# A change to a kernel

A Trainium2 kernel in raw Bass. Each change is traced through the code before it is run; then its result is given, and at the end why.

## The inputs

From the reference program:

~~~python
D_MODEL = 1024
BATCH = 1
SEQ = 512
DEPTH = 1
HEAD_DIM = 64
ROPE_THETA = 10000.0
EPS = 1e-6
ATTN_SCALE = HEAD_DIM ** -0.5
Q_BLOCK = 128
DSA_HEADS = 8
DSA_Q_RANK = 256
DSA_KV_RANK = 128
IDX_HEADS = 8
IDX_DIM = 64
IDX_SCALE = IDX_HEADS ** -0.5 * IDX_DIM ** -0.5
DSA_TOPK_MAX = 256
NSA_HEADS = 8
NSA_KV_HEADS = 2
NSA_GROUP = NSA_HEADS // NSA_KV_HEADS
CMP_BLOCK = 32
CMP_STRIDE = 16
SLC_BLOCK = 64
SLC_COUNT = 16
WINDOW = 512
FORCE_BONUS = 1e4
MIX_WIDTH = DSA_HEADS * HEAD_DIM + NSA_HEADS * HEAD_DIM
IN_SIZES = (DSA_Q_RANK, DSA_KV_RANK, IDX_DIM, IDX_HEADS,
            NSA_HEADS * HEAD_DIM, 3 * 2 * NSA_KV_HEADS * HEAD_DIM, NSA_HEADS * 3)
IN_WIDTH = sum(IN_SIZES)
MEM_LEN = 256
XATTN_HEADS = 4
XATTN_HEAD_DIM = 128
D_FF = 4 * D_MODEL
GRID_W = 64
CTX_LEN = 256
N_ADA = 6
HG_HEADS = 8
HG_DK = 128
HG_DV = 128
HG_CHUNK = 64
CONV_CH = 1024
CONV_K = 31
ATT_HEADS = 8
ATT_KV_HEADS = 4
ATT_GROUP = ATT_HEADS // ATT_KV_HEADS
HEAD_DIM_2 = 128
PEER_HEADS = 8
def setup_inputs(seed=0):
    out = dict(first_inputs(seed))
    for name, value in second_inputs(seed + 1).items():
        if name != "x":
            out[name + "_2"] = value
    return out
def setup_inputs(seed=0):
    import zlib
    import numpy as np
    out = dict(_drawn_inputs(seed))
    spreads = {}
    factors = {'dsa_ckv_g': 4.19,
     'dsa_qn_g': 6.202,
     'dsa_kn_g': 6.979,
     'nsa_qn_g': 6.222,
     'nsa_kn_g': 5.336,
     'norm2_g': 7.792,
     'mem_norm_g': 5.128,
     'xq_norm_g': 7.234,
     'xk_norm_g': 7.205,
     'norm3_g': 4.834,
     'conv_b_2': 60.778,
     'conv_ln_g_2': 19.187,
     'conv_ln_b_2': 19.49,
     'att_qn_g_2': 11.268}
    for name, (base, spread) in spreads.items():
        noise = np.random.default_rng([zlib.crc32(name.encode()), seed]).standard_normal(out[name].shape)
        drawn = base * np.exp(spread * noise) if base else spread * noise
        out[name] = __import__('jax').numpy.asarray(drawn.astype(out[name].dtype))
    for name, factor in factors.items():
        out[name] = (out[name] * factor).astype(out[name].dtype)
    return out
~~~

## The kernel

This version passes the check below. Parts that the changes do not touch are left out, as marked.

~~~python
from contextlib import ExitStack
import numpy as np
import concourse.bass as bass
from concourse import mybir
F32 = mybir.dt.float32
U32 = mybir.dt.uint32
U8 = mybir.dt.uint8
ALU = mybir.AluOpType
ACT = mybir.ActivationFunctionType
AX = mybir.AxisListType.X
EPS = 1e-6
NEG = -1.0e30
# ... lines 13 to 29 left out
class Panel:
    pass
def build(nc, d, out):
    ctx = ExitStack()
    with ctx:
# ... lines 35 to 37 left out
        A = ctx.enter_context(nc.sbuf_tensor("arena", [128, NF], F32))
        LM = ctx.enter_context(nc.sbuf_tensor("lmask", [128, 15 * 128], U8))
        PS = ctx.enter_context(nc.psum_tensor("ps", [128, 8, 512], F32))
        ENG = ("pe", "act", "dve", "pool")
        es = {e: sem("s_" + e) for e in ENG}
        cnt = {e: 0 for e in ENG}
        q = {e: [] for e in ENG + ("sp",)}
        pend = {e: [] for e in ENG}
# ... lines 46 to 77 left out
        def now(*ens):
            return [(es[e], cnt[e]) for e in (ens or ENG) if cnt[e]]
        def barrier():
            for e in ENG:
                pend[e] = pend[e] + [t for o, t in zip(ENG, [(es[o], cnt[o]) for o in ENG]) if t[1] and (o != e or e == "pe")]
# ... lines 83 to 88 stand in the diff
            def run(e):
                for w, v in ts:
                    e.wait_ge(w, v)
                e.dma_start(dst, src).then_inc(s, 16)
            q[en].append(run)
            return (s, 16)
        def panel(src, n):
            i = len(panels)
# ... lines 97 to 103 stand in the diff
                    w, v = panels[i - NSLOT].done
# ... lines 105 to 110 stand in the diff
            o = top[0]
            top[0] += n
            assert top[0] <= NF, top[0]
            return A[:, o:o + n]
        RING = take(NSLOT * 4096)
        X = take(4096).rearrange("p (i n) -> p i n", i=4)
        HTf = take(4096)
        HT = HTf.rearrange("p (k n) -> p k n", k=8)
        CTf = take(2048)
        CT = CTf.rearrange("p (k n) -> p k n", k=8)
# ... lines 121 to 123 left out
        SC = take(16).rearrange("p (k r) -> p k r", r=2)
        MODf = take(32)
        MOD = MODf.rearrange("p (f r) -> p f r", r=2)
        BASE = top[0]
        def cs(n):
            o, w = CST[n]
            return CS[:, o:o + w]
        def pr(n, i=0, w=None):
            o, ww = PAR[n]
            return PR[:, o + i:o + (ww if w is None else i + w)]
        ID = cs("id")
        def bc(ap, n):
            return ap.unsqueeze(2).broadcast_to([ap.shape[0], ap.shape[1], n])
        def rep(ap, n):
            return ap.unsqueeze(1).broadcast_to([ap.shape[0], n, ap.shape[1]])
        free = [None] * 8
        turn = {}
        def bank(*which):
            which = which or tuple(range(8))
            k = turn.get(which, 0)
            turn[which] = k + 1
            return which[k % len(which)]
        def mm(ps, lhsT, rhs, *after, start=True, stop=True, inc=None):
            return op("pe", lambda e: e.matmul(ps, lhsT, rhs, start=start, stop=stop), *after,
                      inc=stop if inc is None else inc)
        def tp(ps, src, *after, inc=False):
            return op("pe", lambda e: e.transpose(ps, src, ID[0:src.shape[0], 0:src.shape[0]]), *after, inc=inc)
        def act(o, i, f, *after, **kw):
            return op("act", lambda e: e.activation(o, i, f, **kw), *after)
        def ts(o, i, s1, s2, o0, o1, *after, en="dve"):
            if o1 is None:
                return op(en, lambda e: e.tensor_scalar(o, i, s1, None, o0), *after)
            return op(en, lambda e: e.tensor_scalar(o, i, s1, s2, o0, o1), *after)
        def tt(o, a, b, f, *after, en="dve"):
            return op(en, lambda e: e.tensor_tensor(o, a, b, f), *after)
        def stt(o, a, s, b, f0, f1, *after):
            return op("dve", lambda e: e.scalar_tensor_tensor(out=o, in0=a, scalar=s, in1=b, op0=f0, op1=f1), *after)
        def red(o, i, f, *after, **kw):
            return op("dve", lambda e: e.tensor_reduce(o, i, AX, f, **kw), *after)
        def cp(en, o, i, *after):
            if en == "act":
                return act(o, i, ACT.Copy, *after)
            return op(en, lambda e: e.tensor_copy(o, i), *after)
# ... lines 167 to 172 left out
        def rstd(o, ss, n, *after):
            t = ts(o, ss, 1.0 / n, EPS, ALU.mult, ALU.add, *after)
            w = o.shape[-1]
            return op("pool", lambda e: e.tensor_tensor(o, o, MH[0:o.shape[0], 0:w], ALU.pow), t)
        def norm_t(src, nt, g, dst, xn, st, *after):
            for i in range(nt):
                t = act(xn[:, i, :], src[:, i, :], ACT.Square, *after, accum_out=st[:, i:i + 1])
            t = rstd(st[:, 4:4 + nt], st[:, 0:nt], 1024, t)
            for i in range(nt):
                t = ts(xn[:, i, :], src[:, i, :], st[:, 4 + i:5 + i], None, ALU.mult, None, t)
            return trans(xn, nt, dst, t, g=g)
# ... lines 184 to 196 left out
        def mm_tok(hT, nk, w, n, nt, evac, *after, banks=(), p=None, i0=0):
            for i in range(nt):
                b = bank(*banks)
                for k in range(nk):
                    t = mm(PS[:, b, 0:n], hT[:, k, (i0 + i) * 128:(i0 + i + 1) * 128], w[:, k, :], after, free[b],
                           start=k == 0, stop=k == nk - 1)
                free[b] = evac(i, PS[:, b, 0:n], t)
            return t
# ... lines 205 to 211 left out
            return t
# ... lines 213 to 229 stand in the diff
                x = sb[j % len(sb)][:, 0:u["S"]]
                z["x"], z["r"] = x, r
                if u["mask"] is not None:
# ... lines 233 to 235 left out
                    src = x
                else:
                    t = red(r[:, 0:1], z["ps"], ALU.max, z["s"], sbr[j % len(sb)])
                    src = z["ps"]
# ... lines 240 to 255 left out
            def pv(j):
                u, z = units[j], st[j]
                b = bank(6, 7)
                dv = u["v"][0].shape[-1]
                for a, v in enumerate(u["v"]):
                    t = mm(PS[:, b, 0:dv], z["p"][:, a * 128:(a + 1) * 128], v, z["t"], free[b], start=a == 0,
                           stop=a == len(u["v"]) - 1)
                ptr[j % len(pt)] = t
# ... lines 264 to 278 stand in the diff
            return p.ap.rearrange("p (k n) -> p k n", k=k)
        def heads(ap, w):
            return ap.rearrange("p (h d) -> p h d", d=w)
        top[0] = BASE
        PJf = take(7040)
        PJ = PJf.rearrange("p (i n) -> p i n", i=4)
        Tf = take(9216)
        T = Tf.rearrange("p (h t) -> p h t", h=18)
# ... lines 287 to 300 stand in the diff
        l_lat = load(LAT, d["w_lat"])
        ROWD = nc.dram_tensor("ada_rows", (8, 512), F32, kind="Internal").ap()
        s_row = [sem("s_row0"), sem("s_row1")]
        def ada_steps():
# ... lines 305 to 307 left out
            for c in range(12):
# ... lines 309 to 322 left out
                else:
                    def put(e, c=c, o=o, t2=t2):
                        e.wait_ge(*t2)
                        e.dma_start(ROWD[c - 4:c - 3, :], o[0:1, :]).then_inc(s_row[c % 2], 16)
                    q["act"].append(put)
                yield
        ada = ada_steps()
        def drain(g, n):
            for _ in range(n):
                if next(g, 0) == 0:
                    return
# ... lines 334 to 337 left out
        for c in range(4):
# ... lines 339 to 344 stand in the diff
        KC = take(64).rearrange("p (g n) -> p g n", g=2)
        BV = take(512).rearrange("p (g n) -> p g n", g=2)
        GT = take(96).rearrange("p (i n) -> p i n", i=4)
        WI = take(32).rearrange("p (i n) -> p i n", i=4)
# ... lines 349 to 354 left out
        CK = HTf[:, 1024:1536].rearrange("p (k n) -> p k n", k=1)
# ... lines 356 to 379 left out
        t_q = trans(PJ[:, :, 256:384], 4, CK, t_c, g=pr("ckv"), nk=1)
# ... lines 381 to 409 left out
        t_n = latent_rstd(0, latent(0))
        for i in range(4):
            RI, t = RIS[i % 2], t_n
# ... lines 413 to 419 stand in the diff
            tt(V, V, bc(r30, 64), ALU.mult)
# ... lines 421 to 440 left out
        barrier()
# ... lines 442 to 444 left out
        top[0] = U1
        KB = take(1024).rearrange("p (l n) -> p l n", l=32)
# ... lines 447 to 451 left out
        for src, dst, pe in ((KT, KB, pr("pe", 0, 32)), (VT, VB1, pr("pe", 32, 32))):
            zero(dst[:, :, 31:32])
            tt(dst[:, 0:16, 0:31], src[:, 0:496].rearrange("p (n l) -> p l n", l=16), bc(pe[:, 0:16], 31), ALU.add, t_kv)
# ... lines 455 to 460 stand in the diff
            t_k = mm(PS[0:32, b, 0:128], KB[:, l, :], pk.ap[:, l * 128:(l + 1) * 128], pk.tok, t, free[b], start=l == 0, stop=l == 31)
        pk.done = t_k
        free[b] = cp("act", KCT[0:32, :], PS[0:32, b, 0:128], t_k)
        pv_ = panel(d["w_cmp"][1], 4096)
        b = bank()
        for l in range(32):
# ... lines 467 to 472 stand in the diff
                t = cp("dve", BV[32 * r:32 * r + 32, g, 64 * r:64 * r + 64], PS[32 * r:32 * r + 32, b, 64 * g:64 * g + 64], t_v)
        free[b] = t
# ... lines 475 to 488 left out
        for g in range(2):
            b = bank()
            t1 = tp(PS[:, b, 0:32], KC2[0:32, 128 * g:128 * g + 128], t, free[b], inc=True)
            free[b] = cp("act", KC[:, g, :], PS[:, b, 0:32], t1)
# ... lines 493 to 534 stand in the diff
                for _ in range(16):
# ... lines 536 to 552 stand in the diff
            t_p = act(SC_, SC_, ACT.Exp, t, scale=SCALE)
# ... lines 554 to 564 left out
            yield
# ... lines 566 to 638 stand in the diff
            return now("dve")
        def to(buf):
# ... lines 641 to 670 stand in the diff
                return ts(OX[:, qt, 128 * h:128 * h + 128], ps, ri, None, ALU.mult, None, t)
            return f
        softmax_units([dict(q=QXT[:, h, 128 * qt:128 * qt + 128], k=KXT[:, h, :], S=256, mask=None, scale=128 ** -0.5, ev="act",
                            v=[VX[:, a, 128 * h:128 * h + 128] for a in range(2)], out=o_x(qt, h))
                       for qt in range(4) for h in range(4)], SB, PT, RW)
# ... lines 676 to 692 stand in the diff
                t = act(o, ps, ACT.Relu, t)
# ... lines 694 to 696 left out
        for c in range(8):
# ... lines 698 to 706 stand in the diff
                    for k in range(8):
                        t = mm(PS[:, b, :], AT[:, 8 * kk + k, 128 * i:128 * i + 128], w[:, k, :], p.tok, t_a, free[b],
                               start=kk == 0 and k == 0, stop=kk == 3 and k == 7, inc=k == 7)
# ... lines 710 to 716 stand in the diff
        def spill(e):
            for s, v in n_x:
                e.wait_ge(s, v)
            e.dma_start(XS, X.rearrange("p i n -> p (i n)")).then_inc(s_spill, 16)
# ... lines 721 to 738 stand in the diff
        OT = X.rearrange("p i n -> p (i n)").rearrange("p (k n) -> p k n", k=8)
        LNT = -87.33654475055310898
        ASIDE = [12, 13, 10, 11] + list(range(18, 24))
        NA = len(ASIDE)
        GD = nc.dram_tensor("aside", (NA, 128, 2048), F32, kind="Internal").ap()
        s_gd = [sem(f"s_gd{j}") for j in range(NA)]
# ... lines 745 to 768 left out
        aside = aside_units()
        CVD = nc.dram_tensor("conv", (128, 4096), F32, kind="Internal").ap()
        s_cv = [sem(f"s_cv{k}") for k in range(8)]
        late = []
        def taps(o):
# ... lines 774 to 785 left out
            for k in range(8):
# ... lines 787 to 801 left out
                (late if k > 4 else q["pool"]).append(put)
# ... lines 803 to 812 stand in the diff
            TFo = top[0]
            TF = take(2048)
            KDT = [take(512) for _ in range(2)]
            STt = take(4096).rearrange("p (d h c v) -> p d h c v", d=2, h=4, c=4)
            EL = take(64)
            Z = top[0]
            assert Z + 5184 <= NF - 1024, (Z + 5184, NF)
            KFc, KBc, BFc, BBc = [take(1024) for _ in range(4)]
            Vc = take(1024).rearrange("p (i n) -> p i n", i=2)
            top[0] = Z
            PTf = take(1024)
# ... lines 824 to 847 stand in the diff
            p.done = mm_feat(HT, 8, w3(p, 8), 4, 512, e_q, p.tok)
            for j, kk, zz, kkc, zzc in ((2, KF, BF, KFc, BFc), (4, KBk, BB, KBc, BBc)):
# ... lines 850 to 902 stand in the diff
                    rk[h % 2] = t
                    for a, c in enumerate(order):
                        ps = PS[:, b, 128 * c:128 * c + 128]
                        e1 = el[:, nc_ * h + c:nc_ * h + c + 1]
# ... lines 907 to 912 left out
# ... lines 913 to 924 stand in the diff
            for hp in range(2):
# ... lines 926 to 975 left out
                for dr, kk, bb_ in ((0, kf2, bf2), (1, kb2, bb2)):
                    for w in (64, 32, 16, 8, 4, 2, 1):
                        W = WL[lv % 4]
# ... lines 979 to 990 left out
                W = WL[0]
# ... lines 992 to 1009 left out
            barrier()
# ... lines 1011 to 1019 left out
# ... lines 1020 to 1026 stand in the diff
        W1 = top[0]
# ... lines 1028 to 1034 left out
        ST = take(64)
# ... lines 1036 to 1038 left out
        def merge(br, src, wname, sg, hook=None, dep=None):
# ... lines 1040 to 1102 left out
        def more_norm():
            drain(norm, 1)
        for j, buf in ((16, KA), (17, VA)):
# ... lines 1106 to 1108 left out
        drain(norm, 10 ** 6)
# ... lines 1110 to 1138 left out
        def more_prep():
            q_made.append(1)
            drain(prep, 1)
# ... lines 1142 to 1144 left out
        merge(1, CV, "w_cv", (SGf, OTf[:, 0:2048]), lambda: drain(prep, 4), ts_[-1])
        drain(prep, 10 ** 6)
        barrier()
# ... lines 1148 to 1150 left out
        barrier()
        SB = [QAf[:, 768 * j:768 * j + 768] for j in range(3)]
        PT = [KAf[:, 768 * j:768 * j + 768] for j in range(2)]
# ... lines 1154 to 1162 left out
        barrier()
        top[0] = W1
# ... lines 1165 to 1172 left out
        ST = take(64)
# ... lines 1174 to 1177 left out
        barrier()
# ... lines 1179 to 1184 left out
        barrier()
# ... lines 1186 to 1189 left out
        def layer_norm(x, tmp, g, b, st, o=None):
# ... lines 1191 to 1198 left out
        po = [panel(d["w_o2"][c], 4096) for c in range(2)]
# ... lines 1200 to 1220 left out
        barrier()
        top[0] = W2 + 256
# ... lines 1223 to 1228 left out
        def query(c):
            def e_p(a, ps, t):
                r = cp("act", qp(4 * c + a), ps, t)
                if c:
                    drain(chosen, 8)
# ... lines 1234 to 1324 left out
        def gather(tab, i, j):
# ... lines 1326 to 1331 left out
            op("pool", lambda e: e.indirect_dma_start(GB[k], None, tab, bass.IndirectOffsetOnAxis(ap=idx, axis=0))
               .then_inc(s_gb[k], 16), gb_free[k], t_sel[i, j // 16], inc=False)
# ... lines 1334 to 1337 left out
        def weigh(i, j0):
            c = slice(j0, j0 + BL)
            x, w, y = DOT[i % 2][:, c], WG[i % 2][:, c], T3[:, 0:BL]
            tt(y, x, x, ALU.mult)
            ts(y, y, 0.044715, 1.0, ALU.mult, ALU.add)
            t = tt(y, y, x, ALU.mult)
            t = act(y, y, ACT.Sigmoid, t, scale=2.0 * 0.7978845608028654)
            tt(w, x, GS[i][:, c], ALU.mult, now("pe"))
            return tt(w, w, y, ALU.mult, t)
# ... lines 1347 to 1395 left out
        for (tab, i, j), (k, t) in ahead(seq):
# ... lines 1397 to 1400 left out
            else:
                t1 = add_row(i, j, k, t, t_w[i, j // BL])
                if j == 127:
                    drain(finish(i, t1), 10 ** 6)
# ... lines 1405 to 1450 left out
    cm = np.zeros((128, 512), f)
# ... lines 1452 to 1528 left out
~~~

## The check

Each version is built for the chip and then run in the instruction-level simulator with its race detector on. The run must end, and the outputs must be finite and agree with the reference within bounds. A version can fail by a data race, a semaphore race, a deadlock, NaN or inf, wrong values, a read of memory that it has not written, or a refusal by the build. The simulator fills memory that was never written with NaN and refuses most reads of bytes that still belong to an earlier tile. The race detector takes semaphore waits and drains, with what follows from them, as order. Queue order serves between TensorE's matmuls and transposes, except in the row-tile case below; on another engine it does not order a compute instruction's write after an earlier compute instruction's read, whatever the distance. It also counts as data races, when nothing orders them, two engines on one PSUM bank and 32-partition quadrant, reads included; two matmuls from different row tiles of one tiling mode into one bank and quadrant; and two Pool instructions in which different Q7 cores both read or both write the same 16 partitions, the cores being counted from each operand's start partition. A wait on an engine's compute instruction covers its earlier compute instructions. Most reads of SBUF or PSUM bytes last written under another tensor's name are refused, padding included.

## Change 1, to the kernel above

~~~diff
--- before.py
+++ after.py
@@ -83,6 +83,7 @@
         NSLOT = 3
         slot_sem = [sem(f"s_w{i}") for i in range(NSLOT)]
         panels = []
+        loads = [0] * NSLOT
         def load(dst, src, *after, en="sp"):
             s = sem(f"s_l{len(q[en])}{en}")
             ts = list(flat(after))
@@ -97,7 +98,8 @@
             p = Panel()
             p.done = None
             p.ap = RING[:, (i % NSLOT) * 4096:(i % NSLOT) * 4096 + n]
-            p.tok = (slot_sem[i % NSLOT], 16 * (i // NSLOT + 1))
+            loads[i % NSLOT] += 1
+            p.tok = (slot_sem[i % NSLOT], 16 * loads[i % NSLOT])
             panels.append(p)
             def run(e):
                 if i >= NSLOT:
@@ -105,6 +107,14 @@
                     e.wait_ge(w, v)
                 e.dma_start(p.ap, src).then_inc(slot_sem[i % NSLOT], 16)
             q["sp"].append(run)
+            return p
+        def scratch():
+            i = len(panels)
+            p = Panel()
+            p.done = None
+            p.ap = RING[:, (i % NSLOT) * 4096:(i % NSLOT) * 4096 + 4096]
+            p.tok = panels[i - NSLOT].done
+            panels.append(p)
             return p
         top = [0]
         def take(n):
@@ -213,17 +223,18 @@
         def softmax_units(units, sb, pt, rows, hook=None):
             n = len(units)
             st = [dict() for _ in range(n)]
+            deep = all(u["S"] <= 512 for u in units)
             ptr = [None] * len(pt)
             sbr = [None] * len(sb)
             def qk(j):
                 u, z = units[j], st[j]
-                b = 2 * (j % 2)
+                b = j % 4 if deep else 2 * (j % 2)
                 z["b"] = b
                 S = u["S"]
                 for c in range(0, S, 512):
                     w = min(512, S - c)
                     z["s"] = mm(PS[:, b + c // 512, 0:w], u["q"], u["k"][:, c:c + w], u.get("dep"), free[b])
-                z["ps"] = PS[:, b:b + 2, :].rearrange("p a n -> p (a n)")[:, 0:S]
+                z["ps"] = PS[:, b:b + 1 + (not deep), :].rearrange("p a n -> p (a n)")[:, 0:S]
             def sm(j):
                 u, z = units[j], st[j]
                 r = rows[j % 4]
@@ -264,15 +275,16 @@
                 r = z["r"]
                 op("dve", lambda e: e.reciprocal(r[:, 3:4], r[:, 2:3]), z["e"])
                 free[b] = u["out"](PS[:, b, 0:dv], r[:, 3:4], t)
-            for j in range(n + 2):
+            lag = 2 if deep else 1
+            for j in range(n + lag + 1):
                 if j < n:
                     qk(j)
-                if 0 <= j - 1 < n:
-                    tr(j - 1)
+                if 0 <= j - lag < n:
+                    tr(j - lag)
                 if j < n:
                     sm(j)
-                if 0 <= j - 2 < n:
-                    pv(j - 2)
+                if 0 <= j - lag - 1 < n:
+                    pv(j - lag - 1)
                 if hook:
                     hook(j)
         def w3(p, k):
@@ -287,14 +299,16 @@
         U0 = top[0]
         XN = take(4096).rearrange("p (i n) -> p i n", i=4)
         ST = take(64)
-        l_x = load(X, d["x"].rearrange("a (i p) n -> p (a i) n", p=128))
+        l_x = [load(X[:, i, :], d["x"][0, 128 * i:128 * i + 128, :]) for i in range(4)]
         l_p = load(PR, d["par"])
         l_c = load(CS, d["cst"])
-        LMF = take(1920)
-        l_m = load(LMF, d["lm"])
         zero(MH, en="pool", v=-0.5)
-        cp("pool", LM[:, :], LMF, l_m)
-        t_h = norm_t(X, 4, pr("n1"), HT, XN, ST, l_x, l_c, l_p)
+        for i in range(4):
+            t = act(XN[:, i, :], X[:, i, :], ACT.Square, l_x[i], accum_out=ST[:, i:i + 1])
+        t = rstd(ST[:, 4:8], ST[:, 0:4], 1024, t)
+        for i in range(4):
+            t = ts(XN[:, i, :], X[:, i, :], ST[:, 4 + i:5 + i], None, ALU.mult, None, t)
+        t_h = trans(XN, 4, HT, t, l_c, l_p, g=pr("n1"))
         top[0] = U0 + 7232
         LAT = take(2176)
         RB = take(1024)
@@ -339,6 +353,9 @@
             n = 512 if c < 3 else 224
             p = panel(d["w_in"][c] if c < 3 else d["w_in_b"], 8 * n)
             p.done = mm_tok(HT, 8, w3(p, 8), n, 4, to_proj(512 * c, n), p.tok, t_h)
+        top[0] = U0 + 4160
+        LMF = take(1920)
+        cp("pool", LM[:, :], LMF, load(LMF, d["lm"]))
         barrier()
         top[0] = U0
         VD = take(256).rearrange("p (i n) -> p i n", i=4)
@@ -413,7 +430,8 @@
             if i < 3:
                 t_n = latent_rstd(i + 1, latent(i + 1))
             V = heads(RI, 64)
-            drain(ada, 4)
+            if i < 3:
+                drain(ada, 4)
             r30 = SS[:, 64 + 32 * (i % 2):94 + 32 * (i % 2)]
             zero(r30[:, 8:16], t, v=1.0)
             zero(r30[:, 25:26], v=1.0)
@@ -455,6 +473,7 @@
             t = tt(dst[:, 16:32, 0:31], src[:, 16:512].rearrange("p (n l) -> p l n", l=16), bc(pe[:, 16:32], 31), ALU.add)
         for r in range(4):
             t = cp("dve", VB[:, :, r, :], VB1)
+        drain(ada, 1)
         pk = panel(d["w_cmp"][0], 4096)
         b = bank()
         for l in range(32):
@@ -467,6 +486,7 @@
             t_v = mm(PS[:, b, 0:128], VB[:, l, :, :].rearrange("p r n -> p (r n)"), pv_.ap[:, l * 128:(l + 1) * 128], pv_.tok, t, free[b],
                      start=l == 0, stop=l == 31)
         pv_.done = t_v
+        drain(ada, 10)
         zero(BV)
         for g in range(2):
             for r in range(4):
@@ -493,42 +513,98 @@
         barrier()
         MEf = CTf
         l_me = load(MEf.rearrange("p (i n) -> p i n", i=2), d["mem"].rearrange("a (i p) n -> p (a i) n", p=128), now(), [(r, 64) for r in s_row], en="pool")
+        def head_norm_steps(x, nh, w, g, sq, st):
+            v = heads(x, w)
+            tt(sq, x, x, ALU.mult)
+            yield
+            red(st[:, 0:nh], heads(sq, w), ALU.add)
+            t = rstd(st[:, 32:32 + nh], st[:, 0:nh], w)
+            yield
+            tt(v, v, bc(st[:, 32:32 + nh], w), ALU.mult, t)
+            yield
+            tt(v, v, rep(g, nh), ALU.mult)
+            yield
+        def memory_steps():
+            sc = scratch()
+            MT = sc.ap[:, 0:2048].rearrange("p (k n) -> p k n", k=8)
+            KXf, SQ = sc.ap[:, 2048:3072], sc.ap[:, 3072:4096]
+            KX = KXf.rearrange("p (i n) -> p i n", i=2)
+            ME = MEf.rearrange("p (i n) -> p i n", i=2)
+            for i in range(2):
+                t = act(SQ, ME[:, i, :], ACT.Square, l_me, sc.tok, accum_out=STM[:, i:i + 1])
+                yield
+            t = rstd(STM[:, 4:6], STM[:, 0:2], 1024, t)
+            yield
+            for i in range(2):
+                t = ts(ME[:, i, :], ME[:, i, :], STM[:, 4 + i:5 + i], None, ALU.mult, None, t)
+                yield
+            for k in range(8):
+                b = bank(6, 7)
+                for i in range(2):
+                    t1 = tp(PS[:, b, 128 * i:128 * i + 128], ME[:, i, 128 * k:128 * k + 128], t, free[b], inc=i == 1)
+                free[b] = act(MT[:, k, :], PS[:, b, 0:256], ACT.Copy, t1, scale=pr("nm")[:, k:k + 1])
+                yield
+            t = now("act")
+            for n, buf in (("w_xk", KX), ("w_xv", VX)):
+                p = panel(d[n][0], 4096)
+                for i in range(2):
+                    p.done = mm_tok(MT, 8, w3(p, 8), 512, 1, lambda _, ps, t: cp("act", buf[:, i, :], ps, t), p.tok, t,
+                                    banks=(6, 7), i0=i)
+                    yield
+            pend["dve"] = pend["dve"] + now("act")
+            yield from head_norm_steps(KXf, 8, 128, pr("xkn"), SQ, STM)
+            t = now("dve")
+            for h in range(4):
+                b = bank(6, 7)
+                for i in range(2):
+                    sc.done = tp(PS[:, b, 128 * i:128 * i + 128], KX[:, i, 128 * h:128 * h + 128], t, free[b], inc=i == 1)
+                free[b] = cp("act", KXT[:, h, :], PS[:, b, 0:256], sc.done)
+                yield
+        for e in ENG:
+            pend[e] = pend[e] + [(r, 64) for r in s_row]
         top[0] = U1
         ID_S = take(512)
-        RL = [take(512) for _ in range(2)]
+        RL = [take(512) for _ in range(3)]
         M8 = take(8)
         MKS = [take(512) for _ in range(2)]
-        SB = [take(512) for _ in range(3)]
-        PT = [take(512) for _ in range(2)]
+        SB = [take(512) for _ in range(4)]
+        PT = [take(512) for _ in range(3)]
         RW = [take(8) for _ in range(4)]
         O = [take(1024) for _ in range(2)]
         SC_ = take(256)
         PC = take(256).rearrange("p (g n) -> p g n", g=2)
         SM = take(32)
+        STM = take(64)
+        KXT = CTf[:, 0:1024].rearrange("p (h n) -> p h n", h=4)
+        VX = CTf[:, 1024:2048].rearrange("p (i n) -> p i n", i=2)
         OT = HT
         SCALE = 64 ** -0.5
+        ORDER = (0, 1, 2, 3)
+        at = {qt: n for n, qt in enumerate(ORDER)}
         def before(qt):
             S = (qt + 1) * 128
             qs = slice(qt * 128, qt * 128 + 128)
             cm = cs("cm")[:, (3 - qt) * 128:512]
             if qt:
-                rl_r = [None, None]
+                rl_r = [None] * 3
                 todo = []
                 def weigh(h, r, t):
                     if h == 0:
-                        rl_r[0] = ts(ID_S[:, 0:S], r, WI[:, qt, 0:1], None, ALU.mult, None, t)
+                        rl_r[h % 3] = ts(ID_S[:, 0:S], r, WI[:, qt, 0:1], None, ALU.mult, None, t)
                     else:
-                        rl_r[h % 2] = stt(ID_S[:, 0:S], r, WI[:, qt, h:h + 1], ID_S[:, 0:S], ALU.mult, ALU.add, t)
+                        rl_r[h % 3] = stt(ID_S[:, 0:S], r, WI[:, qt, h:h + 1], ID_S[:, 0:S], ALU.mult, ALU.add, t)
                 for h in range(8):
                     hs = slice(64 * (h % 2), 64 * (h % 2) + 64)
                     b = bank(6, 7)
                     t = mm(PS[:, b, 0:S], T[hs, 4 + h // 2, qs], T[hs, 13, 0:S], free[b])
-                    r = RL[h % 2][:, 0:S]
-                    t = free[b] = act(r, PS[:, b, 0:S], ACT.Relu, t, rl_r[h % 2])
+                    r = RL[h % 3][:, 0:S]
+                    t = free[b] = act(r, PS[:, b, 0:S], ACT.Relu, t, rl_r[h % 3])
                     todo.append((h, r, t))
                     yield
-                    if h:
+                    if h > 1:
                         weigh(*todo.pop(0))
+                yield
+                weigh(*todo.pop(0))
                 weigh(*todo.pop(0))
                 wk = ID_S[:, 0:S]
                 tt(wk, wk, cm, ALU.add)
@@ -536,17 +612,19 @@
                     yield
                     op("dve", lambda e, wk=wk: e.max(M8, wk))
                     op("dve", lambda e, wk=wk: e.match_replace(wk, M8, wk, -3.0e38))
-                ts(MKS[qt % 2][:, 0:S], wk, -2.0e38, NEG, ALU.is_ge, ALU.mult)
-            o = O[qt % 2]
+                ts(MKS[at[qt] % 2][:, 0:S], wk, -2.0e38, NEG, ALU.is_ge, ALU.mult)
+            o = O[at[qt] % 2]
             sc4 = SC_.rearrange("p (j r n) -> p j r n", j=4, r=2)
             mc = rep(cs("mc")[:, 32 * qt:32 * qt + 32], 4)
+            b = bank(6, 7)
             for r in range(2):
-                b = bank(6, 7)
                 hs = slice(64 * r, 64 * r + 64)
                 for j in range(4):
-                    t = mm(PS[:, b, 32 * j:32 * j + 32], T[hs, 8 + j, qs], KC[hs, j // 2, :], free[b], inc=j == 3)
-                yield
-                free[b] = tt(sc4[:, :, r, :], PS[:, b, 0:128].rearrange("p (j n) -> p j n", j=4), mc, ALU.add, t)
+                    t = mm(PS[:, b, 128 * r + 32 * j:128 * r + 32 * j + 32], T[hs, 8 + j, qs], KC[hs, j // 2, :], free[b],
+                           inc=r == 1 and j == 3)
+            for r in range(2):
+                free[b] = tt(sc4[:, :, r, :], PS[:, b, 128 * r:128 * r + 128].rearrange("p (j n) -> p j n", j=4), mc, ALU.add, t)
+            yield
             s3 = heads(SC_, 32)
             red(SM[:, 0:8], s3, ALU.max)
             t = tt(s3, s3, bc(SM[:, 0:8], 32), ALU.subtract)
@@ -566,73 +644,90 @@
             b = bank(6, 7)
             for g in range(2):
                 t1 = mm(PS[:, b, 256 * g:256 * g + 256], PC[:, g, :], BV[:, g, :], t, free[b])
-            free[b] = tt(heads(o[:, 512:1024], 64), heads(PS[:, b, :], 64), bc(SM[:, 16:24], 64), ALU.mult, t1, o_read[qt % 2])
+            free[b] = tt(heads(o[:, 512:1024], 64), heads(PS[:, b, :], 64), bc(SM[:, 16:24], 64), ALU.mult, t1, o_read[at[qt] % 2])
+            yield
             yield
         def after(qt):
-            o = O[qt % 2]
+            o = O[at[qt] % 2]
             t_o = now("dve")
             for k in range(0, 8, 4):
                 b = bank(6, 7)
                 for a in range(4):
                     t = tp(PS[:, b, a * 128:(a + 1) * 128], o[:, (k + a) * 128:(k + a + 1) * 128], free[b], t_o, inc=a == 3)
-                o_read[qt % 2] = t
+                o_read[at[qt] % 2] = t
                 free[b] = cp("act", OT[:, k:k + 4, qt * 128:qt * 128 + 128], PS[:, b, :].rearrange("p (a n) -> p a n", n=128), t)
         def o_dsa(qt, h):
             def f(ps, ri, t):
-                return ts(O[qt % 2][:, 64 * h:64 * h + 64], ps, ri, None, ALU.mult, None, t, o_read[qt % 2])
+                return ts(O[at[qt] % 2][:, 64 * h:64 * h + 64], ps, ri, None, ALU.mult, None, t, o_read[at[qt] % 2])
             return f
         def o_nsa(qt, h, br):
-            oo = O[qt % 2][:, 512 + 64 * h:576 + 64 * h]
+            oo = O[at[qt] % 2][:, 512 + 64 * h:576 + 64 * h]
             def f(ps, ri, t):
                 tt(SM[:, 24:25], ri, GT[:, qt, 3 * h + br:3 * h + br + 1], ALU.mult, t)
                 return stt(oo, ps, SM[:, 24:25], oo, ALU.mult, ALU.add)
             return f
         units = []
-        for qt in range(4):
+        for qt in ORDER:
             S = (qt + 1) * 128
             qs = slice(qt * 128, qt * 128 + 128)
             cm = cs("cm")[:, (3 - qt) * 128:512]
             for h in range(8):
                 hs = slice(64 * (h % 2), 64 * (h % 2) + 64)
                 g = h // 4
-                units.append(dict(q=T[hs, h // 2, qs], k=T[hs, 12, :], S=S, mask=MKS[qt % 2][:, 0:S] if qt else cm, scale=SCALE,
+                units.append(dict(q=T[hs, h // 2, qs], k=T[hs, 12, :], S=S, mask=MKS[at[qt] % 2][:, 0:S] if qt else cm, scale=SCALE,
                                   ev="act", v=[VD[:, a, :] for a in range(qt + 1)], out=o_dsa(qt, h)))
                 for br, kk, vv in ((1, 14, 1352), (2, 16, 1608)):
                     units.append(dict(q=T[hs, 8 + h // 2, qs], k=T[hs, kk + g, :], S=S, mask=cm, scale=SCALE, ev="act",
                                       v=[PJ[:, a, vv + 64 * g:vv + 64 * g + 64] for a in range(qt + 1)], out=o_nsa(qt, h, br)))
         o_read = [None, None]
-        drain(before(0), 100)
-        coming = [before(qt) for qt in (1, 2, 3)]
+        drain(before(ORDER[0]), 100)
+        coming = [before(qt) for qt in ORDER[1:]]
         def hook(j):
-            qt, r = divmod(j, 24)
-            if r == 2 and qt:
-                after(qt - 1)
-            if qt < 3:
-                drain(coming[qt], 1 + r % 3 // 2 if r < 23 else 100)
+            n, r = divmod(j, 24)
+            if r == 3 and n:
+                after(ORDER[n - 1])
+            if j >= 44:
+                drain(memory, 1)
+            if n < 3:
+                drain(coming[n], 1 + r % 3 // 2 if r < 23 else 100)
+        memory = memory_steps()
         softmax_units(units, SB, PT, RW, hook)
+        drain(memory, 100)
         barrier()
-        after(3)
+        after(ORDER[3])
         barrier()
         def add_x(c):
             def f(i, ps, t):
                 x = X[:, i, c * 512:(c + 1) * 512]
                 return tt(x, x, ps, ALU.add, t)
             return f
-        for c in range(2):
-            p = panel(d["w_out"][c], 4096)
-            p.done = mm_tok(OT, 8, w3(p, 8), 512, 4, add_x(c), p.tok)
+        def proj_norm(src, nk, ws, g, dst, *after):
+            t_n = [None] * 4
+            def turn(i):
+                for k in (0, 4):
+                    b = bank()
+                    for a in range(4):
+                        t = tp(PS[:, b, a * 128:(a + 1) * 128], XN[:, i, (k + a) * 128:(k + a + 1) * 128], t_n[i], free[b],
+                               inc=a == 3)
+                    free[b] = tt(dst[:, k:k + 4, 128 * i:128 * i + 128], PS[:, b, :].rearrange("p (a n) -> p a n", n=128),
+                                 bc(g[:, k:k + 4], 128), ALU.mult, t)
+            for i in range(4):
+                for c in range(2):
+                    p, w = ws[c]
+                    p.done = mm_tok(src, nk, w, 512, 1, lambda _, ps, t: add_x(c)(i, ps, t), p.tok, after, i0=i)
+                t = act(XN[:, i, :], X[:, i, :], ACT.Square, now("dve"), accum_out=ST[:, i:i + 1])
+                t = rstd(ST[:, 4 + i:5 + i], ST[:, i:i + 1], 1024, t)
+                if i:
+                    turn(i - 1)
+                t_n[i] = ts(XN[:, i, :], X[:, i, :], ST[:, 4 + i:5 + i], None, ALU.mult, None, t)
+            turn(3)
+            return now("dve")
+        top[0] = BASE
+        XN = take(4096).rearrange("p (i n) -> p i n", i=4)
+        ST = take(64)
+        po = [panel(d["w_out"][c], 4096) for c in range(2)]
+        t_h = proj_norm(OT, 8, [(p, w3(p, 8)) for p in po], pr("n2"), HT)
         barrier()
-        def head_norm_steps(x, nh, w, g, sq, st):
-            v = heads(x, w)
-            tt(sq, x, x, ALU.mult)
-            yield
-            red(st[:, 0:nh], heads(sq, w), ALU.add)
-            t = rstd(st[:, 32:32 + nh], st[:, 0:nh], w)
-            yield
-            tt(v, v, bc(st[:, 32:32 + nh], w), ALU.mult, t)
-            yield
-            tt(v, v, rep(g, nh), ALU.mult)
-            yield
         def head_norm(*a):
             for _ in head_norm_steps(*a):
                 pass
@@ -641,30 +736,27 @@
             def f(i, ps, t):
                 return cp(ev(), buf[:, i, :], ps, t)
             return f
-        top[0] = BASE
-        ME = MEf.rearrange("p (i n) -> p i n", i=2)
-        XN = take(4096).rearrange("p (i n) -> p i n", i=4)
-        ST = take(64)
-        KXf, VXf, KXTf, QXf, QXTf, OXf, OXTf, SQ = [take(n) for n in (1024, 1024, 1024, 2048, 2048, 2048, 2048, 2048)]
-        KX, VX, QX, OX = [a.rearrange("p (i n) -> p i n", n=512) for a in (KXf, VXf, QXf, OXf)]
-        KXT, QXT, OXT = [a.rearrange("p (h n) -> p h n", h=4) for a in (KXTf, QXTf, OXTf)]
-        SB = [take(256) for _ in range(3)]
-        PT = [take(256) for _ in range(2)]
+        QXf, QXTf, OXf, OXTf, SQ = [take(2048) for _ in range(5)]
+        QX, OX = [a.rearrange("p (i n) -> p i n", n=512) for a in (QXf, OXf)]
+        QXT, OXT = [a.rearrange("p (h n) -> p h n", h=4) for a in (QXTf, OXTf)]
+        SB = [take(256) for _ in range(4)]
+        PT = [take(256) for _ in range(3)]
         RW = [take(8) for _ in range(4)]
-        t_h = norm_t(ME, 2, pr("nm"), CT, XN, ST, l_me)
-        for nm, buf in (("w_xk", KX), ("w_xv", VX)):
-            p = panel(d[nm][0], 4096)
-            p.done = mm_tok(CT, 8, w3(p, 8), 512, 2, to(buf), p.tok, t_h)
-        barrier()
-        t = head_norm(KXf, 8, 128, pr("xkn"), SQ[:, 0:1024], ST)
-        trans(KX, 2, KXT, t, nk=4)
-        barrier()
-        t_h = norm_t(X, 4, pr("n2"), HT, XN, ST)
+        t_q = [None] * 4
+        def turn_q(i):
+            b = bank()
+            for h in range(4):
+                t = tp(PS[:, b, 128 * h:128 * h + 128], QX[:, i, 128 * h:128 * h + 128], t_q[i], free[b], inc=h == 3)
+            free[b] = cp("act", QXT[:, :, 128 * i:128 * i + 128], PS[:, b, :].rearrange("p (a n) -> p a n", n=128), t)
         p = panel(d["w_xq"][0], 4096)
-        p.done = mm_tok(HT, 8, w3(p, 8), 512, 4, to(QX), p.tok, t_h)
-        barrier()
-        t = head_norm(QXf, 16, 128, pr("xqn"), SQ, ST)
-        trans(QX, 4, QXT, t, nk=4)
+        for i in range(4):
+            p.done = mm_tok(HT, 8, w3(p, 8), 512, 1, lambda _, ps, t: cp("act", QX[:, i, :], ps, t), p.tok, t_h, i0=i)
+            pend["dve"] = pend["dve"] + now("act")
+            drain(head_norm_steps(QX[:, i, :], 4, 128, pr("xqn"), SQ[:, 0:512], ST), 10)
+            if i:
+                turn_q(i - 1)
+            t_q[i] = now("dve")
+        turn_q(3)
         barrier()
         def o_x(qt, h):
             def f(ps, ri, t):
@@ -676,17 +768,13 @@
         barrier()
         t_h = trans(OX, 4, OXT, nk=4)
         p = panel(d["w_xo"], 4096)
-        for c in range(2):
-            p.done = mm_tok(OXT, 4, w3(p, 4)[:, :, 512 * c:512 * c + 512], 512, 4, add_x(c), p.tok, t_h)
+        t_h = proj_norm(OXT, 4, [(p, w3(p, 4)[:, :, 512 * c:512 * c + 512]) for c in range(2)], pr("n3"), HT, t_h)
         barrier()
-        top[0] = BASE
-        XN = take(4096).rearrange("p (i n) -> p i n", i=4)
-        ST = take(64)
+        top[0] = BASE + 4160
         CXf = A[:, NF - 2048:NF]
         CX = CXf.rearrange("p (i n) -> p i n", i=2)
         l_cx = load(CX, d["ctx"].rearrange("a (i p) n -> p (a i) n", p=128), now(), en="pool")
         AT = take(16384).rearrange("p (k n) -> p k n", k=32)
-        t_h = norm_t(X, 4, pr("n3"), HT, XN, ST)
         def relu2(c):
             def f(a, ps, t):
                 o = AT[:, 4 * c + a, :]
@@ -698,9 +786,23 @@
             p = panel(d["w_ff_in"][c], 4096)
             p.done = mm_feat(HT, 8, w3(p, 8), 4, 512, relu2(c), p.tok, t_h)
         t_a = now("dve")
+        def modulated(src, nt, dst, r, k, t_x):
+            b = bank(0, 1, 2, 3)
+            for i in range(nt):
+                t = tp(PS[:, b, i * 128:(i + 1) * 128], src[:, i, k * 128:(k + 1) * 128], free[b], t_x, inc=i == nt - 1)
+            o, ps = dst[:, k, :], PS[:, b, 0:128 * nt]
+            if k % 2:
+                free[b] = act(o, ps, ACT.Identity, t, scale=MOD[:, 8 + k, r:r + 1], bias=MOD[:, k, r:r + 1])
+            else:
+                free[b] = ts(o, ps, MOD[:, 8 + k, r:r + 1], MOD[:, k, r:r + 1], ALU.mult, ALU.add, t)
         for c in range(2):
             for kk in range(4):
                 p = panel(d["w_ff_out"][4 * c + kk], 4096)
+                if c == 1 and kk == 2:
+                    for k in range(4):
+                        modulated(X, 4, HT, 0, k, t_x0)
+                    for k in range(8):
+                        modulated(CX, 2, CT, 1, k, l_cx)
                 w = w3(p, 8)
                 for i in range(4):
                     b = 4 * c + i
@@ -710,7 +812,7 @@
                     if kk == 3:
                         free[b] = add_x(c)(i, PS[:, b, :], t)
                 p.done = t
-        barrier()
+            t_x0 = now("dve")
         XS = nc.dram_tensor("x_spill", (128, 4096), F32, kind="Internal").ap()
         s_spill = sem("s_spill")
         n_x = now()
@@ -721,18 +823,8 @@
         q["pool"].append(spill)
         top[0] = BASE
         W0 = top[0]
-        t_m = None
-        for src, nt, dst, r in ((X, 4, HT, 0), (CX, 2, CT, 1)):
-            for k in range(8):
-                b = bank()
-                for i in range(nt):
-                    t = tp(PS[:, b, i * 128:(i + 1) * 128], src[:, i, k * 128:(k + 1) * 128], free[b], l_cx if r else None,
-                           inc=i == nt - 1)
-                o, ps = dst[:, k, :], PS[:, b, 0:128 * nt]
-                if k % 2:
-                    free[b] = act(o, ps, ACT.Identity, t, t_m, scale=MOD[:, 8 + k, r:r + 1], bias=MOD[:, k, r:r + 1])
-                else:
-                    free[b] = ts(o, ps, MOD[:, 8 + k, r:r + 1], MOD[:, k, r:r + 1], ALU.mult, ALU.add, t, t_m)
+        for k in range(4, 8):
+            modulated(X, 4, HT, 0, k, now("dve"))
         barrier()
         for e in ENG:
             pend[e].append((s_spill, 16))
@@ -803,10 +895,13 @@
                 if k < 2:
                     fetch(6 + k)
                 yield
+        quota = [0]
         def fill(n):
-            for _ in range(n):
+            for _ in range(min(n, quota[0])):
+                quota[0] -= 1
                 next(aside, 0)
         for gq in range(2):
+            quota[0] = 4 * NA
             top[0] = W0
             Q, KF, KBk, BF, BB = [take(2048) for _ in range(5)]
             V = take(2048).rearrange("p (i n) -> p i n", i=4)
@@ -824,24 +919,59 @@
             QFB = [take(1024) for _ in range(2)]
             WL = [take(1024) for _ in range(2)] + QFB
             STx = take(64)
-            conv = taps(TFo) if gq else iter(())
+            side_work = [taps(TFo)] if gq else []
+            def side_steps(n):
+                while n and side_work:
+                    if next(side_work[0], 0) == 0:
+                        side_work.pop(0)
+                    else:
+                        n -= 1
+            def c3(ap):
+                return ap.rearrange("p (c t) -> p c t", t=128)
+            def log_sums(B, n, back, lf):
+                act(lf, B, ACT.Abs, t_lf)
+                yield
+                act(lf, lf, ACT.Exp, scale=-1.0)
+                yield
+                t = act(lf, lf, ACT.Ln, bias=1.0)
+                yield
+                stt(lf, B, 0.0, lf, ALU.min, ALU.subtract, t)
+                yield
+                ts(lf, lf, LNT, None, ALU.max, None)
+                yield
+                for c in range(0, n, 128):
+                    op("dve", lambda e, c=c: e.tensor_tensor_scan(B[:, c:c + 128], cs("one"), lf[:, c:c + 128], 0.0,
+                                                                  ALU.mult, ALU.add))
+                    if c % 512 == 384:
+                        yield
+                if back:
+                    e1 = EL[:, 48:48 + n // 128]
+                    tt(lf, lf, B, ALU.subtract)
+                    cp("dve", e1.unsqueeze(2), c3(B)[:, :, 127:128])
+                    yield
+                    tt(c3(B), c3(lf), bc(e1, 128), ALU.add)
+                    yield
+            t_lf = now("dve")
+            STf = A[:, TFo + 3072:TFo + 7168]
+            logs = [[log_sums(BFc, 1024, False, TF[:, 0:1024]), log_sums(BF, 2048, False, STf[:, 0:2048])],
+                    [log_sums(BBc, 1024, True, TF[:, 1024:2048]), log_sums(BB, 2048, True, STf[:, 2048:4096])]]
             def e_q(f, ps, t):
                 o = Q[:, 512 * f:512 * f + 512]
                 t = act(o, ps, ACT.Sigmoid, t)
                 r = tt(o, o, ps, ALU.mult, t)
-                drain(conv, 10)
+                side_steps(10 if gq else 2)
                 return r
             def e_z(kk, zz, n):
                 def f(a, ps, t):
                     act(kk[:, n * a:n * a + n], ps, ACT.Sigmoid, t, scale=-1.0)
                     r = cp("act", zz[:, n * a:n * a + n], ps)
-                    drain(conv, 11 if n == 512 else 6)
+                    side_steps((11 if n == 512 else 6) if gq else 2)
                     return r
                 return f
             def e_v(buf):
                 def f(i, ps, t):
                     r = cp("act", buf[:, i, :], ps, t)
-                    drain(conv, 10)
+                    side_steps(10 if gq else 3)
                     return r
                 return f
             p = panel(d["w_in2"][gq], 4096)
@@ -850,53 +980,40 @@
                 p = panel(d["w_in2"][j + gq], 4096)
                 mm_feat(HT, 8, w3(p, 8), 4, 512, e_z(kk, zz, 512), p.tok)
                 p.done = mm_feat(CT, 8, w3(p, 8), 4, 256, e_z(kkc, zzc, 256))
+                if gq == 0:
+                    side_work += logs[j // 4]
             p = panel(d["w_in2"][6 + gq], 4096)
             mm_tok(HT, 8, w3(p, 8), 512, 4, e_v(V), p.tok)
             p.done = mm_tok(CT, 8, w3(p, 8), 512, 2, e_v(Vc))
             t_v = now("act", "dve")
+            side_steps(10 ** 6)
             if gq:
-                drain(conv, 10 ** 6)
+                fill(16)
                 q["pool"] += late
                 for e in ENG:
                     pend[e] = pend[e] + [(x, 16) for x in s_cv]
-            def c3(ap):
-                return ap.rearrange("p (c t) -> p c t", t=128)
-            def log_sums(B, n, back):
-                lf = TF[:, 0:n]
-                act(lf, B, ACT.Abs, now("dve"))
-                act(lf, lf, ACT.Exp, scale=-1.0)
-                t = act(lf, lf, ACT.Ln, bias=1.0)
-                stt(lf, B, 0.0, lf, ALU.min, ALU.subtract, t)
-                fill(n // 512)
-                ts(lf, lf, LNT, None, ALU.max, None)
-                for c in range(0, n, 128):
-                    op("dve", lambda e, c=c: e.tensor_tensor_scan(B[:, c:c + 128], cs("one"), lf[:, c:c + 128], 0.0,
-                                                                  ALU.mult, ALU.add))
-                if back:
-                    tt(lf, lf, B, ALU.subtract)
-                    cp("dve", EL[:, 0:n // 128].unsqueeze(2), c3(B)[:, :, 127:128])
-                    tt(c3(B), c3(lf), bc(EL[:, 0:n // 128], 128), ALU.add)
-            def states(dr, K, B, v, nc_, first):
-                n = 512 * (nc_ // 4) if nc_ == 4 else 256
-                kd = TF[:, 0:4 * n]
+                t_lf = now("dve")
+                side_work += logs[0] + logs[1]
+                side_steps(10 ** 6)
+            def decay(dr, nc_, B, kd, el):
                 edge = 127 if dr == 0 else 0
-                ne = 4 * nc_
-                el = EL[:, 16 * dr:16 * dr + ne]
                 cp("dve", el.unsqueeze(2), c3(B)[:, :, edge:edge + 1])
                 t = tt(c3(kd), bc(el, 128), c3(B), ALU.subtract)
                 act(el, el, ACT.Exp, t)
-                t = act(kd, kd, ACT.Exp)
-                t_kd = tt(kd, kd, K, ALU.mult, t)
+                return act(kd, kd, ACT.Exp)
+            def states(dr, nc_, kd, el, t_kd, v, first):
+                n = 128 * nc_
                 rk = [None, None]
                 order = list(range(nc_)) if dr == 0 else list(range(nc_))[::-1]
                 for h in range(4):
+                    fill(1 if gq == 0 else 0)
                     kt = KDT[h % 2]
                     b = bank(0, 1, 2, 3)
                     for c in range(nc_):
                         t = tp(PS[:, b, 128 * c:128 * c + 128], kd[:, n * h + 128 * c:n * h + 128 * c + 128], t_kd, free[b],
                                inc=c == nc_ - 1)
                     t_kt = free[b] = cp("act", kt[:, 0:128 * nc_], PS[:, b, 0:128 * nc_], t, rk[h % 2])
-                    b = bank(4, 5, 6, 7)
+                    b = bank(4, 5)
                     for c in range(nc_):
                         t = mm(PS[:, b, 128 * c:128 * c + 128], kt[:, 128 * c:128 * c + 128], v[:, c, 128 * h:128 * h + 128],
                                t_kt, t_v, free[b])
@@ -913,12 +1030,19 @@
                         elif a < 3:
                             o = STt[:, dr, h, order[a + 1], :]
                             free[b] = stt(o, STt[:, dr, h, c, :], e1, ps, ALU.mult, ALU.add, t)
-            for B, n, back in ((BFc, 1024, False), (BBc, 1024, True), (BF, 2048, False), (BB, 2048, True)):
-                log_sums(B, n, back)
-            states(0, KFc, BFc, Vc, 2, True)
-            states(1, KBc, BBc, Vc, 2, True)
-            states(0, KF, BF, V, 4, False)
-            states(1, KBk, BB, V, 4, False)
+            kdc = [TF[:, 1024 * dr:1024 * dr + 1024] for dr in range(2)]
+            elc = [EL[:, 32 + 8 * dr:40 + 8 * dr] for dr in range(2)]
+            kdx = [A[:, Z + 2048 * dr:Z + 2048 * dr + 2048] for dr in range(2)]
+            elx = [EL[:, 16 * dr:16 * dr + 16] for dr in range(2)]
+            t_d = [decay(dr, 2, (BFc, BBc)[dr], kdc[dr], elc[dr]) for dr in range(2)]
+            t_k = [tt(kdc[dr], kdc[dr], (KFc, KBc)[dr], ALU.mult, t_d[dr]) for dr in range(2)]
+            t_d = [decay(dr, 4, (BF, BB)[dr], kdx[dr], elx[dr]) for dr in range(2)]
+            t_x = []
+            for dr in range(2):
+                states(dr, 2, kdc[dr], elc[dr], t_k[dr], Vc, True)
+                t_x.append(tt(kdx[dr], kdx[dr], (KF, KBk)[dr], ALU.mult, t_d[dr]))
+            for dr in range(2):
+                states(dr, 4, kdx[dr], elx[dr], t_x[dr], V, False)
             barrier()
             Of = TF
             O3 = Of.rearrange("p (i n) -> p i n", i=4)
@@ -1020,7 +1144,7 @@
             p.done = mm_tok(HT, 8, w3(p, 8), 512, 4, e_g, p.tok)
             trans(O3, 4, OT[:, 4 * gq:4 * gq + 4, :], now("dve"), nk=4)
             barrier()
-        fill(100)
+        assert next(aside, 0) == 0
         top[0] = W0
         MIXf = take(4096)
         MIX = MIXf.rearrange("p (i n) -> p i n", i=4)
~~~

### Trace

1. Hunks in order.
- `loads`, `scratch()`: slot tokens are counted per load; a ring slot is lent out with no DMA.
- `softmax_units`: `deep` gives score banks `j % 4` and lag 2.
- X is loaded per tile with an inlined norm; `LMF` is loaded later at `U0 + 4160`.
- The `drain(ada, …)` calls move: 4, 4, 4, then 1, then 10.
- `memory_steps`: the memory K/V path runs inside the attention hook on banks 6, 7; `KXT` and `VX` live in `CTf`; `pend` gains `s_row` at 64.
- `RL` becomes 3, `SB` 4, `PT` 3; `ORDER` is the identity.
- Compressed scores: both `r` halves go into one bank.
- The hook calls `after` at `r == 3`.
- `proj_norm` and `turn_q`: per-tile projection, norm and transpose.
- `modulated` moves into the `w_ff_out` loop; a barrier is removed.
- `quota`, `side_steps`, generator `log_sums`, `decay`; `states` uses banks 4, 5; final assert on `aside`.

2. Ring tokens. Are semaphore values right after a scratch turn? Without scratch, `loads[s]` equals `i // NSLOT + 1`. A scratch at index i adds no increment, so the next load on that slot waits for `16 * loads`, the true count. Panel i+3 waits on `panels[i].done`, which is `sc.done`, the last transpose of `KX`. `MT` is read by earlier PE matmuls, and `SQ` by DVE work that `t = now("dve")` puts before that transpose. `sc.tok` guards the first write, `act(SQ, …, l_me, sc.tok)`. The tokens agree with the increments.

3. Deep softmax. With S ≤ 512 each unit fits one bank: j = 0..3 take banks 0..3, and j = 4 reuses bank 0 behind `free[b]`. `rows[j % 4]`: in trip j, `sm(j)` is issued before `pv(j-3)`, on rows j%4 and (j-3)%4, which differ. `pt` has 3 slots and `sb` 4 for lag 2. The banks that `tr` uses are in lines left out. The loop has 96 + 3 trips; `pv(23)` is issued at j = 26 and `after(0)` at j = 27 (`r == 3`), so the last output of tile 0 is covered by `now("dve")`. At j = 96..98, n = 4 and r never reaches 3, so `after(3)` runs once, after the barrier.

4. `LMF` at `U0 + 4160`. `XN` takes 4096 and `ST` 64, so `LMF` starts where it started before: U0+4160..6080, below `LAT` at U0+7232. The Pool copy waits on the load's token, and the following `barrier()` covers the copy before the space is retaken. Nothing else names those bytes in between.

5. Compressed-score matmuls. The passing code took `b = bank(6, 7)` inside `for r in range(2)`, so for qt = 0, drained in one go, r = 0 and r = 1 used different banks, each behind `free[b]`. The new code hoists it:
`b = bank(6, 7)`
`for r in range(2): hs = slice(64 * r, 64 * r + 64)`
`mm(PS[:, b, 128 * r + 32 * j:…], T[hs, 8 + j, qs], KC[hs, j // 2, :], free[b], inc=r == 1 and j == 3)`

6. Run it for `drain(before(ORDER[0]), 100)`, qt = 0, where `if qt:` is skipped and this block comes first.
- r = 0, j = 0..3: operands on partitions 0..63, output columns 0..127 of bank b, partitions 0..127.
- r = 1, j = 0..3: operands on partitions 64..127, output columns 128..255 of the same bank b, partitions 0..127.
The Trainium skill, TensorE: Matmul & The Clock Gate, states that the row of the tile position comes from the operands' start partition. So r = 0 is the row tile at 0 and r = 1 the row tile at 64, both K = 64, M = 128: one tiling mode.

7. Does anything order r = 1, j = 0 after r = 0, j = 3? Its only wait is `free[b]`, the same token that r = 0 had, from the bank's earlier evacuation. `inc` is false for all of r = 0, so no PE increment exists there to wait on. Only queue order remains. The Trainium skill, PSUM — Partial Sum Buffer, says different row tiles cannot use one bank at the same time, software has to synchronise them, and such writes raise the collision error. The check excludes row tiles from PE queue order and counts two such matmuls in one bank and quadrant as a race. All four quadrants overlap here, and disjoint columns do not separate them. This is a PSUM bank conflict, present in the program for each of qt = 0..3.

8. Values in that block, were it ordered: each matmul is a single group with start and stop, at its own columns, so clearing written-bits leaves data in place. Both `tt` evacuations wait on the last matmul `t`. The arithmetic is unchanged, which leaves the conflict as the only fault there.

9. `memory_steps`, from j = 44. `KXT` and `VX` overwrite `ME` in `CTf`. The `VX` writes follow matmuls that come after the `ME` transposes on PE, and `KXT` likewise. The second `act(SQ, …)` is a write after a write on ScalarE; same-engine waits are inside `op`, left out. `tt(sq, x, x)` on DVE is covered by `pend["dve"] + now("act")`. The lambdas over `buf` and `i` are called at once in `mm_tok`. How `op` consumes `pend` is left out.

10. `proj_norm`. With `dst = HT` and `src = OT = HT` in the first call: `turn(i - 1)` writes token columns of tile i-1, whose matmul reads precede its transposes on PE, and later tiles read other columns. Both `w_out` panels are live together, two of three slots. `rstd` writes `ST[:, 4 + i]`, separate per tile. In the `w_xq` loop `ST[:, 32:36]` is rewritten on DVE after a DVE read; same-engine waits are inside `op`, left out.

11. `modulated` at c = 1, kk = 2. Banks 0..3 were evacuated at c = 0, and `free[b]` holds those tokens; the open groups sit in banks 4..7. It reads X columns 0..511 behind `t_x0`. It overwrites `HT` and `CT`, whose last PE reads are earlier in the PE queue than the transposes waited on. The spill reads X after `n_x = now()`.

12. HGRN part. `kdx[0]` covers Z..Z+2048 (`KFc`, `KBc`) and `kdx[1]` covers `BFc`, `BBc`; their DVE reads precede the DVE writes, with order depending on `op`. `Vc` at Z+4096 is untouched. `EL` ranges 0..32, 32..48 and 48..64 are disjoint. The final assert depends on yield counts in `aside_units` and on `fill` calls left out; the count cannot be formed.

13. Weighing. A build refusal by that assert or by space would come first, but no printed line shows one. The hunks before the attention block show no fault. The conflict of steps 5 to 7 holds on every schedule and is met at qt = 0, ahead of the open same-engine questions of steps 10 and 12. The run is expected to fail with a data race on bank 6 or 7 between the r = 0 and r = 1 matmuls.

Verdict before the run: it fails with a data race (chance of passing: 5 in 100).

### Result

The version failed with a data race.

~~~text
PsumBankConflict: PSUM bank conflict (core 0): PE WRITE(ps) and the earlier PE WRITE(ps) both use PSUM bank 6, partitions 0-31, and nothing orders them: the earlier instruction is PE instruction #454 and engine PE is only synchronized with PE instructions through #450. PSUM collision: two Tensor Engine matmuls from different row tiles (stationary operands at SBUF partitions 0 and 64, tiling mode 64x128) write the same PSUM bank quadrant (partitions 0-127 and 0-127) without ordering. The PE array runs different row tiles of one tiling mode concurrently; on trn2 this is NRT error 1004 (PSUM_COLLISION) at 4 or more fp32 columns per matmul and silently wrong sums at 1-2 columns.
Prior Instruction I-748 :  PE Matmult out=[dt.float32@ps_set+3168:[[4096, 128], [1, 32]]] in=[dt.float32@arena_set+42487:[[52700, 64], [1, 32]], dt.float32@arena_set+38615:[[52700, 64], [1, 128]]] start_tensor_calc=True stop_tensor_calc=True tile_size=(64, 128) tile_position=(0, 0) 
Current Instruction I-749 :  PE Matmult out=[dt.float32@ps_set+3200:[[4096, 128], [1, 32]]] in=[dt.float32@arena_set+3415255:[[52700, 64], [1, 32]], dt.float32@arena_set+3409879:[[52700, 64], [1, 128]]] start_tensor_calc=True stop_tensor_calc=True tile_size=(64, 128) tile_position=(64, 0) 
~~~

## Trying a fix

Steps 5 to 7 found it: I-748 is r = 0, j = 3 at `ps_set+3168` (column 96 of bank 6, tile row 0), I-749 is r = 1, j = 0 at 3200 (column 128, tile row 64). Each `r` needs its own bank.

~~~diff
--- before.py
+++ after.py
@@ -617,12 +617,10 @@
             sc4 = SC_.rearrange("p (j r n) -> p j r n", j=4, r=2)
             mc = rep(cs("mc")[:, 32 * qt:32 * qt + 32], 4)
-            b = bank(6, 7)
             for r in range(2):
+                b = bank(6, 7)
                 hs = slice(64 * r, 64 * r + 64)
                 for j in range(4):
-                    t = mm(PS[:, b, 128 * r + 32 * j:128 * r + 32 * j + 32], T[hs, 8 + j, qs], KC[hs, j // 2, :], free[b],
-                           inc=r == 1 and j == 3)
-            for r in range(2):
-                free[b] = tt(sc4[:, :, r, :], PS[:, b, 128 * r:128 * r + 128].rearrange("p (j n) -> p j n", j=4), mc, ALU.add, t)
+                    t = mm(PS[:, b, 32 * j:32 * j + 32], T[hs, 8 + j, qs], KC[hs, j // 2, :], free[b], inc=j == 3)
+                free[b] = tt(sc4[:, :, r, :], PS[:, b, 0:128].rearrange("p (j n) -> p j n", j=4), mc, ALU.add, t)
             yield
             s3 = heads(SC_, 32)
~~~

Two successive `bank(6, 7)` calls give the two row tiles different banks, each behind its own `free[b]`. Each evacuation waits on its own last matmul, which now increments. The single `yield` stays, so the hook's step count is unchanged; only the bank rotation shifts, and every printed user waits on `free[b]`. A second fault could hide later, notably the `aside` assert does not, since the build got through. The remaining risk is in lines left out. Chance of passing: 86 in 100.

The patched version passed the check.

The pass confirms that the bank shared by the two row tiles was the fault the check met; the patched version was not run on a chip. It cures it: each `r` has its own bank and the single `yield` stays. It gives up the packing into one bank; an increment on r = 0, j = 3 and a wait before r = 1 would be another way, untried, so a bank for each `r` is not the only cure. The other hunks passed together, none alone.

## Why change 1 failed

The rule stands in the Trainium skill, PSUM — Partial Sum Buffer, and the message agrees: two row tiles of one tiling mode must not write one bank and quadrant at once, disjoint columns included, and software has to order them.

Before the change the lines were protected at qt = 0 by taking the bank inside the r loop. By the same page a chip meets the fault too: at 32 fp32 columns per matmul the collision is a hardware error (not run).

The trace in hindsight. Steps 5 to 7 decided it, naming the pair of row tiles that the message reports.

Steps 3, 9, 10 and 12 rested partly on left-out lines (`tr`, `op`, `aside_units`). The run got past the build, so the final assert on `aside` and the space asserts hold. The patched version differs from the failing one only in this block, so the same-engine doubts of steps 10 and 12 raise nothing in the checker. The trace named no second fault, and the run showed none.

To carry over. When a change packs several matmul outputs into one PSUM bank, compare the start partitions of their operands: matmuls from different row tiles of one tiling mode that write the same 32-partition quadrant need separate banks, or a semaphore wait or an explicit drain between them, even at disjoint columns.
